# A change to a kernel

A Trainium2 kernel in Tile. Each change is traced through the code before it is run; then its result is given, and at the end why.

## The inputs

From the reference program:

~~~python
D_MODEL = 2048
BATCH = 1
SEQ = 256
DEPTH = 2
HEAD_DIM = 128
MIX_WIDTH = D_MODEL
N_HEADS_A = MIX_WIDTH // (2 * HEAD_DIM)
N_HEADS_B = MIX_WIDTH // (2 * HEAD_DIM)
N_HEADS_C = MIX_WIDTH // HEAD_DIM
N_KV_C = N_HEADS_C // 4
GRID_W = 64
NA_ROW_WIN = 8
NA_COL_WIN = 16
DILATED_BRANCHES = ((128, 1), (512, 4), (2048, 16))
C_RADIUS = 128
BAND_BLOCK = 128
D_FF = 4 * D_MODEL
NORM_EPS = 1e-6
NEG_INF = -1e30
kernel_name = "hybrid_natten_dilated_swa_encoder"
_drawn_inputs = setup_inputs
def setup_inputs(seed: int = 0) -> dict:
    key = jax.random.key(seed)
    ks = jax.random.split(key, 13)
    n_even = (DEPTH + 1) // 2
    n_odd = DEPTH // 2
    d = D_MODEL
    w_even_in = 3 * (N_HEADS_A + N_HEADS_B) * HEAD_DIM
    w_odd_in = (N_HEADS_C + 2 * N_KV_C) * HEAD_DIM
    f32 = jnp.float32
    return {
        'x': jax.random.normal(ks[0], (BATCH, SEQ, d), f32),
        'attn_norm': 1.0 + 0.02 * jax.random.normal(ks[1], (DEPTH, d), f32),
        'mlp_norm': 1.0 + 0.02 * jax.random.normal(ks[2], (DEPTH, d), f32),
        'w_mlp_in': jax.random.normal(ks[3], (DEPTH, d, D_FF), f32) * d ** -0.5,
        'w_mlp_out': jax.random.normal(ks[4], (DEPTH, D_FF, d), f32) * D_FF ** -0.5,
        'even_w_in': jax.random.normal(ks[5], (n_even, d, w_even_in), f32) * d ** -0.5,
        'even_rpb': 0.5 * jax.random.normal(ks[6], (n_even, N_HEADS_A, 2 * NA_ROW_WIN - 1, 2 * NA_COL_WIN - 1), f32),
        'even_w_out': jax.random.normal(ks[7], (n_even, MIX_WIDTH, d), f32) * MIX_WIDTH ** -0.5,
        'odd_w_qkv': jax.random.normal(ks[8], (n_odd, d, w_odd_in), f32) * d ** -0.5,
        'odd_sink': jax.random.normal(ks[9], (n_odd, N_HEADS_C), f32),
        'odd_w_out': jax.random.normal(ks[10], (n_odd, MIX_WIDTH, d), f32) * MIX_WIDTH ** -0.5,
        'final_norm': 1.0 + 0.02 * jax.random.normal(ks[11], (d,), f32),
    }
def setup_inputs(seed=0):
    import zlib
    import numpy as np
    out = dict(_drawn_inputs(seed))
    spreads = {}
    factors = {'attn_norm': 5.169, 'odd_sink': 2.797, 'final_norm': 2.896}
    for name, (base, spread) in spreads.items():
        noise = np.random.default_rng([zlib.crc32(name.encode()), seed]).standard_normal(out[name].shape)
        drawn = base * np.exp(spread * noise) if base else spread * noise
        out[name] = __import__('jax').numpy.asarray(drawn.astype(out[name].dtype))
    for name, factor in factors.items():
        out[name] = (out[name] * factor).astype(out[name].dtype)
    return out
~~~

## The kernel

This version passes the check below.

~~~python
from contextlib import ExitStack
import concourse.bass as bass
import concourse.tile as tile
from concourse import mybir
from concourse._compat import with_exitstack
F32 = mybir.dt.float32
F32R = mybir.dt.float32r
AF = mybir.ActivationFunctionType
ALU = mybir.AluOpType
AX = mybir.AxisListType
PSUM = bass.MemoryType.PSUM
P = 128
T = 256
D = 2048
KT = D // P
FF = 8192
NH = 16
NKV = 4
GRID = 64
NEG = -1e30
EPS = 1e-6
SCALE = 128.0 ** -0.5
TW = 384
HALF = KT // 2
RAW_BUFS = 6
PART_BUFS = 6
def slopes(n):
    return [2.0 ** (-8.0 * (i + 1) / n) for i in range(n)]
@with_exitstack
def encoder(ctx: ExitStack, tc: tile.TileContext, a: dict, outT: bass.AP):
    nc = tc.nc
    const = ctx.enter_context(tc.tile_pool(name="const", bufs=1))
    raw = ctx.enter_context(tc.tile_pool(name="raw", bufs=RAW_BUFS))
    whi = ctx.enter_context(tc.tile_pool(name="whi", bufs=PART_BUFS))
    wlo = ctx.enter_context(tc.tile_pool(name="wlo", bufs=PART_BUFS))
    work = ctx.enter_context(tc.tile_pool(name="work", bufs=3))
    acc_ps = ctx.enter_context(tc.tile_pool(name="acc_ps", bufs=3, space=PSUM))
    aux_ps = ctx.enter_context(tc.tile_pool(name="aux_ps", bufs=1, space=PSUM))
    xs = const.tile([P, KT, T], F32, name="xs")
    u = const.tile([P, KT, 2, T], F32R, name="u")
    g = const.tile([P, 5, KT], F32, name="g")
    tabs = const.tile([P, 3, TW], F32, name="tabs")
    mask_a = const.tile([P, GRID], F32, name="mask_a")
    sink = const.tile([P, NH], F32, name="sink")
    sink_neg = const.tile([P, NH], F32, name="sink_neg")
    ident = const.tile([P, P], F32, name="ident")
    ones = const.tile([P, P], F32, name="ones")
    eps = const.tile([P, 1], F32, name="eps")
    ssq = const.tile([P, T], F32, name="ssq")
    rb = const.tile([P, T], F32, name="rb")
    rb2 = const.tile([P, T], F32, name="rb2")
    rcol = const.tile([P, 2], F32, name="rcol")
    warmed = const.tile([P, 1], F32, name="warmed")
    nc.scalar.dma_start(g, a["gains"])
    nc.vector.memset(eps, EPS)
    nc.vector.memset(ones, 1.0)
    def warm(func, after):
        nc.scalar.activation(warmed, after, func)
    warm(AF.Sqrt, eps)
    def split(hi, lo, src):
        nc.scalar.activation(hi, src, AF.Copy)
        nc.vector.tensor_sub(lo, src, hi.bitcast(F32))
    AHEAD = 2
    pending = []
    loaded = []
    def need(units):
        for src in units:
            pending.extend([src[:, :HALF, :], src[:, HALF:, :]])
    def take_half():
        while pending and len(loaded) <= AHEAD:
            r = raw.tile([P, HALF, P], F32, name="r")
            nc.sync.dma_start(r, pending.pop(0))
            h = whi.tile([P, HALF, P], F32R, name="h")
            l = wlo.tile([P, HALF, P], F32R, name="l")
            split(h, l, r)
            loaded.append((h, l))
        return loaded.pop(0)
    def take_unit():
        return [take_half() for _ in range(2)]
    now = [0]
    tasks = []
    def later(steps, fn):
        tasks.append((now[0] + steps, len(tasks), fn))
        tasks.sort(key=lambda t: t[0])
    def run_due():
        while tasks and tasks[0][0] <= now[0]:
            tasks.pop(0)[2]()
    def tick():
        now[0] += 1
        run_due()
    def finish_tasks():
        while tasks:
            now[0] = max(now[0], tasks[0][0])
            run_due()
    def k_range(ps, parts, act, ks, first=True, last=True, summed=False):
        for k in ks:
            h, l = parts[k // HALF]
            start, stop = first and k == 0, last and k == KT - 1
            if summed:
                nc.tensor.matmul(ps[:, :T], h[:, k % HALF, :], act[:, k, 0, :], start=start, stop=False)
                nc.tensor.matmul(ps[:, :T], h[:, k % HALF, :], act[:, k, 1, :], start=False, stop=False)
            else:
                nc.tensor.matmul(ps, h[:, k % HALF, :], act[:, k].rearrange("p a t -> p (a t)"),
                                 start=start, stop=False)
            nc.tensor.matmul(ps[:, :T], l[:, k % HALF, :], act[:, k, 0, :], start=False, stop=stop)
            if k % 4 == 3:
                tick()
    def unit(done, act, srcs=1, summed=False):
        ps = acc_ps.tile([P, 2 * T], F32, name="acc")
        for i in range(srcs):
            k_range(ps, take_unit(), act[:, i * KT:(i + 1) * KT], range(KT), i == 0, i == srcs - 1, summed)
        done(ps)
    def some_units(done, act):
        ps = [acc_ps.tile([P, 2 * T], F32, name="acc") for _ in done]
        parts = []
        for i in range(len(done)):
            parts.append(take_unit())
            k_range(ps[i], parts[i], act, range(KT - 2))
        if act is not u:
            finish_tasks()
        for i in range(len(done)):
            k_range(ps[i], parts[i], act, range(KT - 2, KT))
            done[i](ps[i])
    def joined(ps):
        t = work.tile([P, T], F32, name="t", bufs=2)
        nc.scalar.activation(t, ps[:, T:], AF.Copy)
        z = work.tile([P, T], F32, name="z", bufs=4)
        nc.vector.tensor_add(z, ps[:, :T], t)
        return z
    def gained(k, which):
        x, gk = xs[:, k, :], g[:, which, k:k + 1]
        if which == 4:
            nc.scalar.activation(x, x, AF.Copy, scale=gk)
        else:
            nc.scalar.activation(u[:, k, 0, :], x, AF.Copy, scale=gk)
            nc.vector.scalar_tensor_tensor(u[:, k, 1, :], x, gk, u[:, k, 0, :].bitcast(F32),
                                           op0=ALU.mult, op1=ALU.subtract)
    def squares(k):
        if k == 0:
            nc.scalar.activation(ssq, xs[:, k, :], AF.Square)
        else:
            sq = work.tile([P, T], F32, name="sq", bufs=2)
            nc.scalar.activation(sq, xs[:, k, :], AF.Square)
            nc.vector.tensor_add(ssq, ssq, sq)
    norm = {"ready": False, "waiting": []}
    def finish_norm(last=None, to=None):
        ps = aux_ps.tile([P, 512], F32, name="m_ps", bufs=2)
        parts = [ssq] if last is None else [ssq, last]
        for j in range(2):
            for n, part in enumerate(parts):
                nc.tensor.matmul(ps[:, j:j + 1], part[:, j * P:(j + 1) * P], ones[:, 0:1],
                                 start=n == 0, stop=n == len(parts) - 1)
        r0, v, e = (work.tile([P, 2], F32, name=n, bufs=1) for n in ("r0", "v", "e"))
        nc.scalar.activation(r0, ps[:, :2], AF.Sqrt, bias=eps, scale=1.0 / D)
        nc.vector.tensor_scalar(v, ps[:, :2], 1.0 / D, EPS, op0=ALU.mult, op1=ALU.add)
        nc.vector.reciprocal(r0, r0)
        nc.vector.scalar_tensor_tensor(e, r0, -0.5, r0, op0=ALU.mult, op1=ALU.mult)
        nc.vector.tensor_mul(e, e, v)
        nc.vector.scalar_tensor_tensor(rcol, e, 1.5, r0, op0=ALU.add, op1=ALU.mult)
        diag = work.tile([P, 2, P], F32, name="diag", bufs=1)
        for j in range(2):
            nc.vector.tensor_scalar(diag[:, j, :], ident, rcol[:, j:j + 1], None, op0=ALU.mult)
        def along():
            out = aux_ps.tile([P, 512], F32, name="m_ps", bufs=2)
            nc.tensor.matmul(out[:, :T], ones, diag.rearrange("p j t -> p (j t)"), start=True, stop=True)
            to(out[:, :T])
        return along
    def norm_for_heads():
        def to(r):
            nc.vector.tensor_copy(rb, r)
            norm["ready"] = True
            while norm["waiting"]:
                norm["waiting"].pop(0)()
        later(2, finish_norm(to=to))
        warm(AF.Exp, rcol[:, 0:1])
    def norm_for_mlp():
        def to(r):
            nc.scalar.activation(rb2, r, AF.Square)
        later(2, finish_norm(to=to))
        norm["ready"] = False
    def head_parts(pool, name, bufs, scale, keep):
        def done(ps):
            z = joined(ps)
            def rest():
                nc.vector.scalar_tensor_tensor(z, z, scale, rb, op0=ALU.mult, op1=ALU.mult)
                w = pool.tile([P, 2, T], F32R, name=name, bufs=bufs)
                split(w[:, 0, :], w[:, 1, :], z)
                keep.append(w)
            if norm["ready"]:
                rest()
            else:
                norm["waiting"].append(rest)
        return done
    def value_pair(pool, keep):
        ps = acc_ps.tile([P, 2, T], F32, name="acc")
        for half in range(2):
            parts = take_unit()
            for kk in range(HALF):
                k = half * HALF + kk
                h, l = (w.rearrange("p k c -> p (k c)")[:, (kk % 4) * T:(kk % 4 + 1) * T] for w in parts[kk // 4])
                for j in range(2):
                    js = slice(j * P, (j + 1) * P)
                    for n, (x, y) in enumerate(((0, h), (0, l), (1, h))):
                        nc.tensor.matmul(ps[:, j, :], u[:, k, x, js], y,
                                         start=k == 0 and j == 0 and n == 0,
                                         stop=k == KT - 1 and n == 2, skip_group_check=True)
                if kk % 2 == 1:
                    tick()
        assert norm["ready"]
        w = pool.tile([P, 2, 2, T], F32R, name="v", bufs=1)
        for j in range(2):
            nc.scalar.activation(w[:, 0, j, :], ps[:, j, :], AF.Copy, scale=rcol[:, j:j + 1])
            nc.vector.scalar_tensor_tensor(w[:, 1, j, :], ps[:, j, :], rcol[:, j:j + 1],
                                           w[:, 0, j, :].bitcast(F32), op0=ALU.mult, op1=ALU.subtract)
        keep.append(w)
    def attend(pool, o, head, q, k, v, side, biases, sunk=False):
        def scores():
            if not q or not k:
                later(1, scores)
                return
            qh, kh, bias = q[0], k[0], biases()
            s_ps = aux_ps.tile([P, 2, T], F32, name="s_ps", bufs=2)
            for i in range(2):
                qs = slice(i * P, (i + 1) * P)
                for n, (x, y) in enumerate(((0, 0), (0, 1), (1, 0))):
                    nc.tensor.matmul(s_ps[:, i, :], qh[:, x, qs], kh[:, y, :], start=n == 0, stop=n == 2)
            s = pool.tile([P, 2, T], F32, name="s", bufs=2)
            st = pool.tile([P, 8], F32, name="st", bufs=4)
            rd = pool.tile([P, 2], F32, name="rd", bufs=4)
            for i in range(2):
                nc.vector.tensor_tensor_reduce(s[:, i, :], s_ps[:, i, :], bias[i], -1.0, 3e38,
                                               ALU.add, ALU.min, st[:, i:i + 1])
            nm, den = st[:, 0:2], st[:, 2:4]
            if sunk:
                nc.vector.tensor_scalar(nm, nm, sink_neg[:, head:head + 1], None, op0=ALU.min)
            for i in range(2):
                nc.scalar.activation(s[:, i, :], s[:, i, :], AF.Exp, bias=st[:, i:i + 1], scale=-1.0,
                                     accum_out=st[:, 2 + i:3 + i])
            if sunk:
                nc.scalar.activation(st[:, 6:8], nm, AF.Exp, bias=sink[:, head:head + 1])
                nc.vector.tensor_add(den, den, st[:, 6:8])
            nc.vector.reciprocal(rd, den)
            for i in range(2):
                nc.vector.tensor_scalar(s[:, i, :], s[:, i, :], rd[:, i:i + 1], None, op0=ALU.mult)
            later(LAG_P, lambda: weights(s))
        def weights(s):
            p_ps = aux_ps.tile([P, 2, T], F32, name="p_ps", bufs=1)
            for j in range(2):
                for i in range(2):
                    nc.tensor.transpose(p_ps[:, j, i * P:(i + 1) * P], s[:, i, j * P:(j + 1) * P], ident)
            pt = pool.tile([P, 2, 2, T], F32R, name="pt", bufs=2)
            split(pt[:, 0], pt[:, 1], p_ps)
            state["pt"] = pt
            state["at"] = now[0]
            try_values()
        def try_values():
            if not v or now[0] < state["at"] + LAG_O:
                later(1, try_values)
            else:
                values()
        def values():
            pt, vv = state["pt"], v[0]
            o_ps = aux_ps.tile([P, 512], F32, name="m_ps", bufs=2)
            n = 0
            for j in range(2):
                for x, y in ((0, 0), (0, 1), (1, 0)):
                    nc.tensor.matmul(o_ps[:, :T], vv[:, x, j, side * P:(side + 1) * P], pt[:, y, j, :],
                                     start=n == 0, stop=n == 5)
                    n += 1
            split(o[:, head, 0, :], o[:, head, 1, :], o_ps[:, :T])
        state = {}
        later(LAG_S, scores)
    LAG_S, LAG_P, LAG_O = 3, 4, 3
    def project_out(o, which):
        def done(c):
            def fn(ps):
                z = joined(ps)
                nc.vector.tensor_add(xs[:, c, :], xs[:, c, :], z)
                gained(c, which)
                squares(c)
            return fn
        some_units([done(c) for c in range(3)], o)
        for c in range(3, KT):
            unit(done(c), o)
            if c == 8:
                warm(AF.Sqrt, ssq[:, 0:1])
    def toeplitz(pool, slope, which):
        def fn():
            t = pool.tile([P, TW], F32, name="toep", bufs=2)
            nc.vector.scalar_tensor_tensor(t, tabs[:, 0, :], -slope, tabs[:, which, :],
                                           op0=ALU.mult, op1=ALU.add)
            return [t[:, P - P * i:P - P * i + T] for i in range(2)]
        return fn
    def mlp(layer, which_next):
        with tc.tile_pool(name=f"mlp{layer}", bufs=1) as pool:
            for b in range(2):
                hid = pool.tile([P, 2 * KT, 2, T], F32R, name="hid")
                def hidden(j):
                    def fn(ps):
                        z = joined(ps)
                        nc.vector.scalar_tensor_tensor(z, z, 0.0, z, op0=ALU.max, op1=ALU.mult)
                        split(hid[:, j, 0, :], hid[:, j, 1, :], z)
                    return fn
                def added(c, final):
                    def fn(ps):
                        z = ps[:, :T] if final else joined(ps)
                        y = work.tile([P, T], F32, name="y", bufs=1)
                        nc.vector.tensor_mul(y, z, rb2)
                        nc.vector.tensor_add(xs[:, c, :], xs[:, c, :], y)
                        if b == 1:
                            if final:
                                gained_last()
                            elif which_next == 4:
                                squares(c)
                                gained(c, which_next)
                            else:
                                gained(c, which_next)
                                squares(c)
                    return fn
                if b == 0:
                    some_units([hidden(0), hidden(1)], u)
                    later(2, norm_for_mlp)
                for j in range(2 if b == 0 else 0, 2 * KT):
                    unit(hidden(j), u)
                for c in range(KT):
                    final = which_next == 4 and b == 1 and c == KT - 1
                    unit(added(c, final), hid, srcs=2, summed=final)
    w0, w1 = a["even_w_in"], a["odd_w_qkv"]
    for p in range(8):
        base = 2 * p if p < 4 else 24 + 2 * (p - 4)
        for i in range(2):
            need([w0[base + i], w0[base + 8 + i]])
        need([a["even_w_v"][p, i] for i in range(2)])
    need([a["even_w_out"][c] for c in range(KT)])
    def mlp_units(layer):
        for b in range(2):
            need([a["w_mlp_in"][layer, b * 2 * KT + j] for j in range(2 * KT)])
            need([a["w_mlp_out"][layer, b, c, i] for c in range(KT) for i in range(2)])
    mlp_units(0)
    for p in range(2):
        need([w1[NH + 2 * p + i] for i in range(2)])
        need([a["odd_w_v"][p, i] for i in range(2)])
        need([w1[8 * p + i] for i in range(8)])
    need([a["odd_w_out"][c] for c in range(KT)])
    mlp_units(1)
    STARTERS = 3
    GROUPS = ((0, 2), (2, 4), (4, 8), (8, 12), (12, 16))
    starters = [[pending.pop(0) for _ in range(2)] for _ in range(STARTERS)]
    sps = [acc_ps.tile([P, 2 * T], F32, name="acc") for _ in range(STARTERS)]
    rs = [[raw.tile([P, HALF, P], F32, name="r") for _ in range(STARTERS)] for _ in range(2)]
    for k0, k1 in GROUPS:
        nc.sync.dma_start(xs[:, k0:k1, :], a["xT"][:, k0:k1, :])
        ks = slice(k0 % HALF, (k1 - 1) % HALF + 1)
        for i in range(STARTERS):
            nc.sync.dma_start(rs[k0 // HALF][i][:, ks, :], starters[i][k0 // HALF][:, ks, :])
    nc.gpsimd.dma_start(ident, a["ident"])
    nc.gpsimd.dma_start(mask_a, a["mask_a"])
    nc.gpsimd.dma_start(tabs, a["tabs"])
    nc.gpsimd.dma_start(sink, a["sink"].partition_broadcast(P))
    nc.gpsimd.tensor_scalar(sink_neg, sink, -1.0, None, op0=ALU.mult)
    hl = [None] * STARTERS
    for k0, k1 in GROUPS:
        ks = slice(k0 % HALF, (k1 - 1) % HALF + 1)
        if k0 % HALF == 0:
            hl = [(whi.tile([P, HALF, P], F32R, name="h"), wlo.tile([P, HALF, P], F32R, name="l"))
                  for _ in range(STARTERS)]
        for i in range(STARTERS):
            split(hl[i][0][:, ks, :], hl[i][1][:, ks, :], rs[k0 // HALF][i][:, ks, :])
            if i == 0:
                for k in range(k0, k1):
                    gained(k, 0)
        for i in range(STARTERS):
            h, l = hl[i]
            for k in range(k0, k1):
                nc.tensor.matmul(sps[i], h[:, k % HALF, :], u[:, k].rearrange("p a t -> p (a t)"),
                                 start=k == 0, stop=False)
                nc.tensor.matmul(sps[i][:, :T], l[:, k % HALF, :], u[:, k, 0, :], start=False, stop=k == KT - 1)
    def some_squares(gi):
        def fn():
            for k in range(4 * gi, 4 * gi + 4):
                squares(k)
        return fn
    for gi in range(4):
        later(1 + gi, some_squares(gi))
    later(8, norm_for_heads)
    with tc.tile_pool(name="attn0", bufs=1) as pool:
        o = pool.tile([P, NH, 2, T], F32R, name="o")
        sl = slopes(8)
        def grid_bias(h):
            def fn():
                rel = rels[h]
                return [rel[:, 2 - 2 * i:6 - 2 * i, :].rearrange("p j c -> p (j c)") for i in range(2)]
            return fn
        rels = []
        def make_grid_bias(h):
            rev = pool.tile([P, 6, GRID], F32, name="rev", bufs=1)
            for r in range(2):
                src = bass.AP(tensor=a["rpb"].tensor, offset=a["rpb"].offset + h * 465 + (5 - r) * 31 - 48,
                              ap=[[1, GRID], [31, 6], [1, GRID]])
                nc.gpsimd.dma_start(rev[r * GRID:(r + 1) * GRID], src)
            rel = pool.tile([P, 6, GRID], F32, name="rel", bufs=4)
            nc.gpsimd.tensor_tensor(rel, rev[:, :, ::-1], mask_a[:, None, :].to_broadcast([P, 6, GRID]),
                                    op=ALU.add)
            rels.append(rel)
        for h in range(2):
            make_grid_bias(h)
        for p in range(8):
            q, k, v = [[], []], [[], []], []
            for i in range(2):
                for j, (dst, name, sc) in enumerate(((q, "q", SCALE), (k, "k", 1.0))):
                    done = head_parts(pool, name, 2, sc, dst[i])
                    if p == 0 and 2 * i + j < STARTERS:
                        done(sps[2 * i + j])
                    else:
                        unit(done, u)
                h = 2 * p + i
                attend(pool, o, h, q[i], k[i], v, i,
                       grid_bias(h) if h < 8 else toeplitz(pool, sl[h - 8], 1))
            if p < 3:
                for h in range(2 * p + 2, 2 * p + 4):
                    make_grid_bias(h)
            value_pair(pool, v)
        project_out(o, 1)
        finish_tasks()
    mlp(0, 2)
    with tc.tile_pool(name="attn1", bufs=1) as pool:
        o = pool.tile([P, NH, 2, T], F32R, name="o")
        sl = slopes(16)
        for p in range(2):
            k, v = [[], []], []
            done = [head_parts(pool, "k", 2, 1.0, k[i]) for i in range(2)]
            if p == 0:
                some_units(done, u)
                later(2, norm_for_heads)
            else:
                for i in range(2):
                    unit(done[i], u)
            value_pair(pool, v)
            for i in range(8):
                h = 8 * p + i
                q = []
                unit(head_parts(pool, "q", 2, SCALE, q), u)
                attend(pool, o, h, q, k[i // 4], v, i // 4, toeplitz(pool, sl[h], 2), True)
        project_out(o, 3)
        finish_tasks()
    last_sq = work.tile([P, T], F32, name="last_sq", bufs=1)
    def gained_last():
        nc.scalar.activation(last_sq, xs[:, KT - 1, :], AF.Square)
        gained(KT - 1, 4)
    mlp(1, 4)
    def to(r):
        for k0, k1 in ((0, 1), (1, 2)) + tuple((k, k + 2) for k in range(2, KT, 2)):
            ks = slice(k0, k1)
            nc.vector.tensor_mul(xs[:, ks, :], xs[:, ks, :], r[:, None, :].to_broadcast([P, k1 - k0, T]))
            nc.sync.dma_start(outT[:, ks, :], xs[:, ks, :])
    finish_norm(last_sq, to)()
def _tables(np):
    d = np.abs(np.arange(P)[:, None] - np.arange(TW)[None, :] + P)
    count = (d <= 64).astype(np.int64) + (d % 4 == 0) + (d % 16 == 0)
    tabs = np.zeros((P, 3, TW), np.float32)
    tabs[:, 0] = d
    tabs[:, 1] = np.where(count > 0, np.log(np.maximum(count, 1)), NEG)
    tabs[:, 2] = np.where(d <= 128, 0.0, NEG)
    c = np.arange(P) % GRID
    start = np.clip(c - 8, 0, GRID - 16)
    col = np.arange(GRID)[None, :]
    inside = (col >= start[:, None]) & (col < start[:, None] + 16)
    return tabs, np.where(inside, 0.0, NEG).astype(np.float32)
def _units(np, w):
    k, n = w.shape
    return np.ascontiguousarray(w.reshape(k // P, P, n // P, P).transpose(2, 1, 0, 3))
def _value_units(np, w):
    k, n = w.shape
    return np.ascontiguousarray(
        w.reshape(2, KT // 2, P, n // T, T).transpose(3, 0, 2, 1, 4).reshape(n // T, 2, P, KT, P))
def kernel(**inputs):
    import numpy as np
    import concourse.bacc as bacc
    from concourse.bass_utils import run_bass_kernel_spmd
    x = {k: np.asarray(v) for k, v in inputs.items()}
    tabs, mask_a = _tables(np)
    gains = np.concatenate([np.stack([x["attn_norm"][i], x["mlp_norm"][i]]) for i in range(2)]
                           + [x["final_norm"][None]])
    host = {
        "xT": x["x"][0].T.reshape(KT, P, T).transpose(1, 0, 2),
        "gains": gains.reshape(5, KT, P).transpose(2, 0, 1),
        "tabs": tabs,
        "mask_a": mask_a,
        "ident": np.eye(P, dtype=np.float32),
        "rpb": x["even_rpb"][0][:, :, ::-1],
        "sink": x["odd_sink"][0],
        "even_w_in": _units(np, x["even_w_in"][0]),
        "even_w_v": np.concatenate([_value_units(np, x["even_w_in"][0][:, c:c + 1024]) for c in (2048, 5120)]),
        "odd_w_v": _value_units(np, x["odd_w_qkv"][0][:, 2560:]),
        "even_w_out": _units(np, x["even_w_out"][0]),
        "odd_w_qkv": _units(np, x["odd_w_qkv"][0]),
        "odd_w_out": _units(np, x["odd_w_out"][0]),
        "w_mlp_in": np.stack([_units(np, x["w_mlp_in"][i]) for i in range(2)]),
        "w_mlp_out": np.ascontiguousarray(
            x["w_mlp_out"].reshape(2, 2, 2, KT, P, KT, P).transpose(0, 1, 5, 2, 4, 3, 6)),
    }
    nc = bacc.Bacc("TRN2", target_bir_lowering=False, num_devices=1)
    arrays, args = {}, {}
    for name, v in host.items():
        v = np.ascontiguousarray(v)
        arrays[f"in_{name}"] = v
        args[name] = nc.dram_tensor(f"in_{name}", v.shape, mybir.dt.from_np(v.dtype), kind="ExternalInput").ap()
    outT = nc.dram_tensor("outT", (P, KT, T), F32, kind="ExternalOutput").ap()
    with tile.TileContext(nc) as tc:
        encoder(tc, args, outT)
    r = run_bass_kernel_spmd(nc, [arrays], core_ids=[0])
    got = r.results[0]["outT"]
    return np.ascontiguousarray(got.transpose(1, 0, 2).reshape(1, D, T).transpose(0, 2, 1))
~~~

## The check

Each version is built for the chip and then run in the instruction-level simulator with its race detector on. The run must end, and the outputs must be finite and agree with the reference within bounds. A version can fail by a data race, a semaphore race, a deadlock, NaN or inf, wrong values, a read of memory that it has not written, or a refusal by the build. The simulator fills memory that was never written with NaN and refuses most reads of bytes that still belong to an earlier tile. Tile gives a tile its slot at its first write; tiles of one tag take their slots in the order in which the code first writes them, while other ready work may be reordered; a deadlock over slots is found when the kernel is built. The race detector takes semaphore waits and drains, with what follows from them, as order. Queue order serves between TensorE's matmuls and transposes, except in the row-tile case below; on another engine it does not order a compute instruction's write after an earlier compute instruction's read, whatever the distance. It also counts as data races, when nothing orders them, two engines on one PSUM bank and 32-partition quadrant, reads included; two matmuls from different row tiles of one tiling mode into one bank and quadrant; and two Pool instructions in which different Q7 cores both read or both write the same 16 partitions, the cores being counted from each operand's start partition. A wait on an engine's compute instruction covers its earlier compute instructions. Most reads of SBUF or PSUM bytes last written under another tensor's name are refused, padding included.

## Change 1, to the kernel above

~~~diff
--- before.py
+++ after.py
@@ -23,7 +23,7 @@
 TW = 384
 HALF = KT // 2
 RAW_BUFS = 6
-PART_BUFS = 6
+PART_BUFS = 5
 def slopes(n):
     return [2.0 ** (-8.0 * (i + 1) / n) for i in range(n)]
 @with_exitstack
@@ -33,6 +33,7 @@
     raw = ctx.enter_context(tc.tile_pool(name="raw", bufs=RAW_BUFS))
     whi = ctx.enter_context(tc.tile_pool(name="whi", bufs=PART_BUFS))
     wlo = ctx.enter_context(tc.tile_pool(name="wlo", bufs=PART_BUFS))
+    held_w = ctx.enter_context(tc.tile_pool(name="held_w", bufs=3))
     work = ctx.enter_context(tc.tile_pool(name="work", bufs=3))
     acc_ps = ctx.enter_context(tc.tile_pool(name="acc_ps", bufs=3, space=PSUM))
     aux_ps = ctx.enter_context(tc.tile_pool(name="aux_ps", bufs=1, space=PSUM))
@@ -52,8 +53,8 @@
     rcol = const.tile([P, 2], F32, name="rcol")
     warmed = const.tile([P, 1], F32, name="warmed")
     nc.scalar.dma_start(g, a["gains"])
+    nc.vector.memset(ones, 1.0)
     nc.vector.memset(eps, EPS)
-    nc.vector.memset(ones, 1.0)
     def warm(func, after):
         nc.scalar.activation(warmed, after, func)
     warm(AF.Sqrt, eps)
@@ -63,20 +64,26 @@
     AHEAD = 2
     pending = []
     loaded = []
-    def need(units):
-        for src in units:
-            pending.extend([src[:, :HALF, :], src[:, HALF:, :]])
+    def need(units, held=0):
+        for i, src in enumerate(units):
+            pending.extend([(src[:, :HALF, :], HALF), (src[:, HALF:, :], HALF - 2 if i < held else HALF)])
     def take_half():
         while pending and len(loaded) <= AHEAD:
+            src, n = pending.pop(0)
             r = raw.tile([P, HALF, P], F32, name="r")
-            nc.sync.dma_start(r, pending.pop(0))
+            nc.sync.dma_start(r, src)
             h = whi.tile([P, HALF, P], F32R, name="h")
             l = wlo.tile([P, HALF, P], F32R, name="l")
-            split(h, l, r)
-            loaded.append((h, l))
+            split(h[:, :n, :], l[:, :n, :], r[:, :n, :])
+            tiles = [(h[:, k, :], l[:, k, :]) for k in range(n)]
+            if n < HALF:
+                h, l = (held_w.tile([P, 2, P], F32R, name=name) for name in ("hh", "hl"))
+                split(h, l, r[:, n:, :])
+                tiles += [(h[:, k, :], l[:, k, :]) for k in range(2)]
+            loaded.append((h, l, tiles))
         return loaded.pop(0)
     def take_unit():
-        return [take_half() for _ in range(2)]
+        return take_half()[2] + take_half()[2]
     now = [0]
     tasks = []
     def later(steps, fn):
@@ -94,15 +101,15 @@
             run_due()
     def k_range(ps, parts, act, ks, first=True, last=True, summed=False):
         for k in ks:
-            h, l = parts[k // HALF]
+            h, l = parts[k]
             start, stop = first and k == 0, last and k == KT - 1
             if summed:
-                nc.tensor.matmul(ps[:, :T], h[:, k % HALF, :], act[:, k, 0, :], start=start, stop=False)
-                nc.tensor.matmul(ps[:, :T], h[:, k % HALF, :], act[:, k, 1, :], start=False, stop=False)
+                nc.tensor.matmul(ps[:, :T], h, act[:, k, 0, :], start=start, stop=False)
+                nc.tensor.matmul(ps[:, :T], h, act[:, k, 1, :], start=False, stop=False)
             else:
-                nc.tensor.matmul(ps, h[:, k % HALF, :], act[:, k].rearrange("p a t -> p (a t)"),
+                nc.tensor.matmul(ps, h, act[:, k].rearrange("p a t -> p (a t)"),
                                  start=start, stop=False)
-            nc.tensor.matmul(ps[:, :T], l[:, k % HALF, :], act[:, k, 0, :], start=False, stop=stop)
+            nc.tensor.matmul(ps[:, :T], l, act[:, k, 0, :], start=False, stop=stop)
             if k % 4 == 3:
                 tick()
     def unit(done, act, srcs=1, summed=False):
@@ -194,7 +201,7 @@
     def value_pair(pool, keep):
         ps = acc_ps.tile([P, 2, T], F32, name="acc")
         for half in range(2):
-            parts = take_unit()
+            parts = [take_half()[:2] for _ in range(2)]
             for kk in range(HALF):
                 k = half * HALF + kk
                 h, l = (w.rearrange("p k c -> p (k c)")[:, (kk % 4) * T:(kk % 4 + 1) * T] for w in parts[kk // 4])
@@ -270,7 +277,7 @@
             split(o[:, head, 0, :], o[:, head, 1, :], o_ps[:, :T])
         state = {}
         later(LAG_S, scores)
-    LAG_S, LAG_P, LAG_O = 3, 4, 3
+    LAG_S, LAG_P, LAG_O = 5, 4, 3
     def project_out(o, which):
         def done(c):
             def fn(ps):
@@ -331,21 +338,25 @@
         for i in range(2):
             need([w0[base + i], w0[base + 8 + i]])
         need([a["even_w_v"][p, i] for i in range(2)])
-    need([a["even_w_out"][c] for c in range(KT)])
+    need([a["even_w_out"][c] for c in range(KT)], 3)
     def mlp_units(layer):
         for b in range(2):
-            need([a["w_mlp_in"][layer, b * 2 * KT + j] for j in range(2 * KT)])
+            need([a["w_mlp_in"][layer, b * 2 * KT + j] for j in range(2 * KT)],
+                 2 if b == 0 else 0)
             need([a["w_mlp_out"][layer, b, c, i] for c in range(KT) for i in range(2)])
     mlp_units(0)
     for p in range(2):
-        need([w1[NH + 2 * p + i] for i in range(2)])
+        need([w1[NH + 2 * p + i] for i in range(2)], 2 if p == 0 else 0)
         need([a["odd_w_v"][p, i] for i in range(2)])
         need([w1[8 * p + i] for i in range(8)])
-    need([a["odd_w_out"][c] for c in range(KT)])
+    need([a["odd_w_out"][c] for c in range(KT)], 3)
     mlp_units(1)
+    wps = aux_ps.tile([P, 512], F32, name="m_ps", bufs=2)
+    for _ in range(10):
+        nc.tensor.matmul(wps[:, :P], ones, ones, start=True, stop=True)
     STARTERS = 3
     GROUPS = ((0, 2), (2, 4), (4, 8), (8, 12), (12, 16))
-    starters = [[pending.pop(0) for _ in range(2)] for _ in range(STARTERS)]
+    starters = [[pending.pop(0)[0] for _ in range(2)] for _ in range(STARTERS)]
     sps = [acc_ps.tile([P, 2 * T], F32, name="acc") for _ in range(STARTERS)]
     rs = [[raw.tile([P, HALF, P], F32, name="r") for _ in range(STARTERS)] for _ in range(2)]
     for k0, k1 in GROUPS:
~~~

### Trace

1. Diff, in order.
 - `PART_BUFS` 6→5: the slots of tags h and l, 4096 B each.
 - New pool `held_w`, tags hh and hl, 3 bufs of 1024 B.
 - The memsets of `ones` and `eps` swap places.
 - `need`/`take_half`/`take_unit`: pending holds (src, n); held second halves put k 6,7 in hh/hl; a unit becomes a list of 16 (h, l) pairs.
 - `k_range` indexes `parts[k]`; `value_pair` takes `take_half()[:2]`.
 - `LAG_S` 3→5.
 - `need(..., 3)`, `2`, `2`, `3` mark held units.
 - Ten matmuls on `ones` into an m_ps tile.
 - Starters take `pending.pop(0)[0]`.

2. Space. h and l lose 2 x 4096 = 8192 B; hh and hl add 2 x 3 x 1024 = 6144 B. The total shrinks by 2048 B. PSUM: acc 3, s_ps 2, p_ps 1, m_ps 2 gives 8 banks, no new tag.

3. Memset order. `warm(AF.Sqrt, eps)` comes after both memsets, and the dependency comes from the tile access. Nothing else reads either earlier.

4. Does the starter section deadlock with five slots and six h tiles? Half 0 takes three slots. At k0 = 8 three more tiles are made; the first two take free slots, and the third's first write, `split(hl[2][0]...)`, needs a half-0 tile released. That tile's last readers are the matmuls of group (4,8), written earlier and depending only on earlier splits and `gained`. No cycle.

5. Does the steady loop deadlock with five? When a unit has taken halves n and n+1, n+2 and n+3 are also loaded: four live tiles. A fifth is written only after the earlier unit's matmuls have been emitted. In `some_units`, the h tile of a held half is read only for k ≤ 13; k = 14,15 use hh/hl. So each 4 KiB slot frees before the deferred tail, and 3 held pairs fit 3 slots. The 2-unit calls use two pairs. Lookahead loads after the third held half are unheld, and the next held group comes many units later. Closed.

6. Indices. With n = 6, `tiles` has 6 + 2 entries; unheld halves have 8. `take_unit` joins 16, so `parts[15]` exists. The value units are never held, so `take_half()[:2]` gives the full 8-wide tiles. The held counts match their callers: 3 in both `project_out`s, 2 at b == 0 of each `mlp`, 2 for the odd k pair.

7. Warm-up matmuls. Operands are `ones` in SBUF, written by the memset before. The output is 128 fp32 columns in one bank, always with `start=True`. Later m_ps tiles are written by start matmuls before they are read. The Trainium skill says that such a matmul clears the bits and overwrites, so the leftover 128.0 values cannot leak in.

8. `LAG_S`, attn0. A unit gives 4 ticks and a value pair 8. At p = 0, scores wait until `along` at tick 10; `norm["ready"]` holds when value_pair ends at 12. At p = 1 (start 12): k2 ends at 20, scores 25, weights 29, v exists after 36, values 37. Head 3: k ends 28, scores 33, weights 37, values 40. The next q tile is at 40 and reuses the slot read at 25; the next v is at 60. rel 4 is made at 28, after scores of head 0 at 10. Slots hold.

9. attn0's end. p = 7 ends at tick 180; head 13 belongs to p = 6, which ended at 156, and its values were emitted at 160. `project_out` reads k ≤ 13 before `finish_tasks`, so only heads 14 and 15 may be late, and those are covered by `finish_tasks()`. Closed for layer 0.

10. attn1, slots. Let N be the tick after the first k units. `along` runs at N+4, value_pair ends at N+8, q_i ends at N+12+4i, scores_i at N+17+4i, weights at N+21+4i, values at N+24+4i. q_{i+2} at N+20+4i reuses the slot read at N+17+4i. At p = 1, the second new k is at N+48, after scores 7 at N+45; the new v is at N+56, after values 7 at N+52. No deadlock.

11. attn1's end: is every `o` head up to 13 written before `project_out(o, 3)` reads it? Here heads finish every 4 ticks with no value pair after the last one. Let A be the tick at which `attend` for head 15 is called; `project_out` follows with no tick between. Head 13 was attended at A−8.
 - scores: A−8+5 = A−3.
 - weights: `LAG_P` = 4, so A+1; `state["at"]` = A+1.
 - values: the test `now[0] < state["at"] + LAG_O` holds until A+4.
 Unit 0 runs `k_range(ps[i], parts[i], act, range(KT - 2))`, that is k = 0..13, with ticks after k = 3, 7, 11. So k = 12 and 13 are emitted at now = A+3. Head 12 was attended at A−12 and is written at A, in time. Head 13's `split(o[:, head, 0, :], ...)` is emitted at A+4, during unit 1.

12. Same sum with the former lag of 3: scores A−5, weights A−1, values A+2, before A+3. So the old value left one tick and the new one misses by one.

13. Does anything repair the order? `finish_tasks()` in `some_units` comes only after all three first passes. Tile draws dependencies from code order, so the matmul on `act[:, 13]` sees no earlier writer in that `o`; head 13's later write merely waits for the read. `o` is a fresh tile of pool attn1, given its slot at head 0's write, in space that the closed pools of attn0 and mlp0 used. Row 13's 2 KiB have no writer under this name.

14. Weighed: held halves, slots and warm-up close. One certain fault remains, on every schedule: in layer 1's `project_out`, unit 0's k = 13 matmul reads `o[:, 13]` before head 13's values are issued. The forecast is a refused read of bytes that are unwritten or still another tile's; NaN or wrong values would only follow if that read were let through.

Verdict before the run: it reads memory that it has not written, or goes out of bounds (chance of passing: 4 in 100).

### Result

The version read memory that it had not written, or went out of bounds.

~~~text
RuntimeError: Attempt to read data for sbuf tensor o_10972 (id: 1695) accessed memory that's potentially conflicting with
  - hid_7685 (line 304, id: 1181)
~~~

## Trying a fix

Step 11 found it: tensor o_10972 (id 1695) is layer 1's `o`, read at row 13 before head 13's values. The conflicting hid_7685 (line 304, id 1181) is a `hid` tile of the closed mlp0 pool. Lag 4 puts those values at A+3, before k = 12, 13.

~~~diff
--- before.py
+++ after.py
@@ -278,5 +278,5 @@
         state = {}
         later(LAG_S, scores)
-    LAG_S, LAG_P, LAG_O = 5, 4, 3
+    LAG_S, LAG_P, LAG_O = 4, 4, 3
     def project_out(o, which):
         def done(c):
~~~

Head 13 now has scores at A-4, weights at A and values at A+3. The tick after k = 11 of unit 0 runs them before the k = 12 and 13 matmuls are written, so every row read has its writer. No slack is left, but the tick order is fixed in code. Slot reuse lies between lags 3 and 5, and no space changes. A fault hidden in the held halves or the warm-up remains the main risk. Chance of passing: 92 in 100.

The patched version passed the check.

The run confirms lag 4: head 13's write now precedes unit 0's read of row 13; the patched version was not run on a chip. The patch cures the fault by moving the write and adds no extra ordering. It gives up one of the two added ticks, in both layers, and leaves no slack in layer 1. Keeping `LAG_S` at 5 with `LAG_P` at 3 would also give A+3, as would a separate lag for attn1.

## Why change 1 failed

The rule that decides the case is that Tile draws dependencies from the code's emission order, with the check's refusal of an earlier tile's bytes. Before the change, only the count of lags protected row 13. A chip would be harmed: the code has the matmul consume stale `hid` data and never redo it (not run).

The trace in hindsight. The forecast of the trace was right. Step 11 decided it, and step 12 recounts the old lag correctly. Step 9 holds too: in layer 0 head 13 lands at 160, before `project_out` starts at 180. Step 13's expectation that the bytes came from the closed pools is borne out by the message. The failing run reached the simulator, so the build found no slot deadlock, as steps 4, 5, 8 and 10 argued. The patched version passed with the held halves, five slots and the warm-up matmuls in place, so no second fault was hidden behind the first.

To carry over. When a lag in a hand-written task schedule grows, recount the tick at which each late head's write is emitted against the first read by the consumer, separately for each layer. Here only the layer without a value pair after its last heads failed.
